# A change to a kernel

A Trainium2 kernel in raw Bass. Each change is traced through the code before it is run; then its result is given, and at the end why.

## The inputs

From the reference program:

~~~python
D_MODEL = 1024
BATCH = 1
SEQ = 256
DEPTH = 2
DEC_BATCH = 8
DEC_SEQ = 4
PAST_LEN = 1024
PAGE_SIZE = 128
N_AB = (DEPTH + 1) // 2
N_C = DEPTH // 2
MLA_HEADS = 8
Q_LORA = 384
KV_LORA = 256
NOPE_DIM = 64
ROPE_DIM = 32
QK_DIM = NOPE_DIM + ROPE_DIM
V_DIM = 64
ROPE_THETA = 10000.0
Q_BLOCK = 128
GLA_HEADS = 4
GLA_DK = 128
GLA_DV = 128
GLA_GATE_RANK = 16
GLA_TAU = 16.0
GLA_CHUNK = 64
S5_GROUP = 16
S5_GROUPS = D_MODEL // S5_GROUP
S5_STATE = 64
DT_MIN = 0.001
DT_MAX = 0.1
D_FF = 4 * D_MODEL
PLE_DIM = 256
EPS = 1e-6
IN_SPLITS = (Q_LORA, KV_LORA, ROPE_DIM, GLA_HEADS * GLA_DK, GLA_HEADS * GLA_DK,
             GLA_HEADS * GLA_DV, GLA_GATE_RANK, GLA_HEADS * GLA_DV)
IN_AB = sum(IN_SPLITS)
MIX_AB = MLA_HEADS * V_DIM + GLA_HEADS * GLA_DV
kernel_name = 'mla_gla_s5_hybrid_step'
~~~

The reference program's inputs, by name, type and shape:

~~~text
x_prompt: float32 [1, 256, 1024]
x_sample: float32 [8, 4, 1024]
cache_ckv: float32 [1, 80, 128, 256]
cache_kpe: float32 [1, 80, 128, 32]
state_gla: float32 [1, 8, 4, 128, 128]
state_s5_re: float32 [1, 8, 64, 64]
state_s5_im: float32 [1, 8, 64, 64]
page_table: int32 [8, 8]
p_prompt: float32 [2, 1, 256, 256]
p_sample: float32 [2, 8, 4, 256]
g_norm_ab: float32 [1, 1024]
w_in_ab: float32 [1, 1024, 2736]
g_qlat: float32 [1, 384]
w_uq: float32 [1, 384, 768]
g_kvlat: float32 [1, 256]
w_ukv: float32 [1, 256, 1024]
g_qh: float32 [1, 96]
g_kh: float32 [1, 96]
w_gla_a2: float32 [1, 16, 512]
b_gla_a: float32 [1, 512]
g_gla_o: float32 [1, 128]
w_out_ab: float32 [1, 1024, 1024]
g_norm_c: float32 [1, 1024]
s5_a_re: float32 [1, 64, 64]
s5_a_im: float32 [1, 64, 64]
s5_log_dt: float32 [1, 64]
s5_b_re: float32 [1, 64, 64, 16]
s5_b_im: float32 [1, 64, 64, 16]
s5_c_re: float32 [1, 64, 16, 64]
s5_c_im: float32 [1, 64, 16, 64]
s5_d: float32 [1, 1024]
w_glu: float32 [1, 1024, 2048]
g_norm_mlp: float32 [2, 1024]
w_up: float32 [2, 1024, 4096]
w_down: float32 [2, 4096, 1024]
g_norm_ple: float32 [2, 1024]
w_ple_gate: float32 [2, 1024, 1024]
w_ple_proj: float32 [2, 256, 1024]
~~~

## The kernel

This version passes the check below. Parts that the changes do not touch are left out, as marked.

~~~python
from contextlib import ExitStack
import numpy as np
# ... lines 3 to 8 stand in the diff
AX = mybir.AxisListType
P = 128
D, DB = 1024, 8
TP, NS, TS = 256, 8, 4
TN = NS * TS
T = TP + TN
H, NOPE, ROPE, VD = 8, 64, 32, 64
QK = NOPE + ROPE
QB, KB = 3, 2
# ... lines 18 to 23 left out
FB = 32
SB = 32
# ... lines 26 to 29 left out
RING = 5
UNIT = 2048
NEG = -1e30
UNITS = (["cq01", "cq2kv0", "kv1x"] + ["gq0", "gq1", "gk0", "gk1", "gv0", "gv1", "gr0", "gr1"]
         + [f"out{i}" for i in range(4)]
         + [f"up0_{i}" for i in range(16)] + [f"down0_{i}" for i in range(16)] + ["proj0"] + [f"gate0_{i}" for i in range(4)]
# ... lines 36 to 41 stand in the diff
        out[name] = (at, n)
        at += n
    return out, at
CONST, NCONST = lay([("ident", 128), ("tri", 128), ("tri4", 32), ("causal", 384), ("newmask", 32),
                     ("perm", 128), ("cosN", T), ("sinN", T), ("cosC", 256), ("sinC", 256), ("page4", 4),
                     ("seqmask", 8)])
PARAM, NPARAM = lay([("g_ab", 8), ("g_mlp0", 8), ("g_ple0", 8), ("g_c", 8), ("g_mlp1", 8), ("g_ple1", 8),
                     ("g_qlat", 3), ("g_kvlat", 2), ("g_qh", 1), ("g_kh", 1), ("g_kpe", 1), ("g_o", 1),
                     ("s5_d", 32), ("a_re", 32), ("a_im", 32), ("log_dt", 32)])
AB, NAB = lay([("wuq", QB * H * QK), ("wuk", KB * 512), ("wuv", KB * 512), ("cqn", QB * T), ("ckvn", KB * T),
# ... lines 52 to 54 left out
S5A, NS5 = lay([("Bre", SB * 128), ("Bim", SB * 128), ("Cre", SB * 5 * 32), ("Cim", SB * 5 * 32), ("toep", SB * 128),
                ("a2", FB * T), ("coef", 20 * 32)])
NARENA = max(NAB, NS5)
class Groups:
    def __init__(self):
        self.of = {}
        self.order = {"main": 0, "side": 0}
        self.freed = [0] * 8
    def add(self, name, kind, readers=1):
        n = self.order[kind]
        bank = n % 4 + (4 if kind == "side" else 0)
        self.of[name] = (kind, bank, n + 1, self.freed[bank], readers)
        self.order[kind] += 1
        self.freed[bank] += readers
def plan():
# ... lines 70 to 155 left out
    for L in range(2):
# ... lines 157 to 170 left out
        if L == 0:
# ... lines 172 to 175 left out
        for i in range(8):
            main(("down", L, i))
        side(("ss", 2 + 3 * L))
        for i in range(8):
            main(("proj", L, i))
            main(("gate", L, i), 1)
    return g
def program(nc, ins, outs):
    g = plan()
    ctx = ExitStack()
# ... lines 186 to 204 stand in the diff
            v = buf[:, offset:offset + size]
            if shape:
                keys = list(shape)
                v = v.rearrange("p (" + " ".join(keys) + ") -> p " + " ".join(keys), **{k: shape[k] for k in keys})
            return v
        ab = lambda name, **s: view(arena, *AB[name], **s)
        s5 = lambda name, **s: view(arena, *S5A[name], **s)
        cst = lambda name, **s: view(const, *CONST[name], **s)
        prm = lambda name, **s: view(par, *PARAM[name], **s)
        bc = lambda ap, shape: ap.broadcast_to(shape)
        h3 = view(hT, 0, DB * T, b=DB, t=T)
        n3 = view(nT, 0, DB * T, b=DB, t=T)
        sq3 = view(sq, 0, 4 * T, b=4, t=T)
        o1024, o96, o128, o1 = (ones[:, i * P:(i + 1) * P] for i in range(4))
        p3 = view(pT, 0, 2 * T, b=2, t=T)
        tA = tmp[:, 0:T]
        tB = tmp[:, T:2 * T]
# ... lines 222 to 255 left out
        at = kto
# ... lines 257 to 285 left out
        mix = n3
        Bre, Bim = s5("Bre", s=SB, i=4, c=32), s5("Bim", s=SB, i=4, c=32)
        Cre, Cim = s5("Cre", s=SB, i=5, c=32), s5("Cim", s=SB, i=5, c=32)
        toep = s5("toep", s=SB, i=4, c=32)
        a2 = s5("a2", f=FB, t=T)
        to0, a20, b0 = S5A["toep"][0], S5A["a2"][0], S5A["Bre"][0]
        braw = [view(arena, to0 + 512 * i, 512, s=SB, c=16) for i in range(2)]
# ... lines 293 to 298 stand in the diff
        rt = [view(arena, to + SB * JP * 2 + 1024 * i, 1024) for i in range(2)]
        vs0 = to + 3 * SB * JP
        vs = view(arena, vs0, 512, r=2, s=SB, b=NS)
        fin0 = vs0 + 512
        fin = view(arena, fin0, 64, r=2, s=SB)
        X = view(arena, b0, 2 * SB * 128, r=2, s=SB, j=128)
        x0v = view(pT, 0, 512, r=2, s=SB, b=NS)
        zq = [view(nT, 512 * i, 512, r=2, s=4, j=JP) for i in range(2)]
        zs = [view(nT, 1024 + 512 * i, 512, r=2, s=4, j=JP) for i in range(2)]
# ... lines 308 to 312 left out
        def sems(names):
            return [sem(n) for n in names.split()]
        (const_in, params_in, x_in, w_in, lin_in, p_in0, p_in1, kpe_in, table_in, wukT_in, s5raw_in, x0_in, stack_in,
         unstack_in, out_done) = sems("const_in params_in x_in w_in lin_in p_in0 p_in1 kpe_in table_in wukT_in s5raw_in x0_in "
                                      "stack_in unstack_in out_done")
        main_ready, side_ready, sumsq_step, atto_half, cpage_used = sems("main_ready side_ready sumsq_step atto_half cpage_used")
        dve_step, act_step = sems("dve_step act_step")
        (ones_set, ga_one, qbd_zero, s5_zero, toep_zero, sq_ready, n_ready, cqn_ready, ckvn_ready, kpeg_ready, kpe_squared, kper_ready, qh_ready, kh_ready,
# ... lines 321 to 332 stand in the diff
        page_in = [sem(f"page_in{i}") for i in range(4)]
        table2_in = sem("table2_in")
        cpage_in = [sem(f"cpage_in{i}") for i in range(SLOTS)]
        evacuated = [sem(f"evacuated{i}") for i in range(8)]
        block = ctx.enter_context(nc.Block())
        def result(eng, name):
            kind, bank, n = g.of[name][:3]
            eng.wait_ge(main_ready if kind == "main" else side_ready, n)
            return PS[bank]
        def bank_of(name):
            return evacuated[g.of[name][1]]
        def copied(eng, name, n=None):
            _, bank, _, before, readers = g.of[name]
            eng.wait_ge(evacuated[bank], before + (readers if n is None else n))
        def unit_done(u):
            n = UNITS[u]
            last = {"cq01": "cq1", "cq2kv0": "ckv0", "kv1x": "ga"}.get(n)
            if last is None:
                if n[:2] in ("gq", "gk", "gr"):
                    last = (n[:2], 2 * int(n[2]) + 1)
                elif n[:2] == "gv":
                    last = ("gv", int(n[2]), 2)
                elif n[:3] == "out":
                    last = ("out", 2 * int(n[3:]) + 1)
                elif n[:2] == "up":
                    last = ("up", int(n[2]), 2 * int(n[4:]) + 1)
                elif n[:4] == "down":
                    last = ("down", int(n[4]), int(n[6:]) // 2)
                elif n[:4] == "proj":
                    last = ("proj", int(n[4]), 7)
                elif n[:4] == "gate":
                    last = ("gate", int(n[4]), 2 * int(n[6:]) + 1)
                else:
                    last = ("glu_g", int(n[3:]))
            return g.of[last][2]
        def stack(eng, tokens):
            for i in tokens:
                for q in range(4):
                    eng.dma_start(ustk[32 * i:32 * i + 32].rearrange("p (b q) j -> p b q j", q=4)[:, :, q],
                                  n3[32 * q:32 * q + 32, :, i * J:(i + 1) * J]).then_inc(stack_in, 16)
        def unstack(eng, tokens):
            for i in tokens:
                for q in range(4):
                    eng.dma_start(n3[32 * q:32 * q + 32, :, i * J:(i + 1) * J],
                                  ustk[32 * i:32 * i + 32].rearrange("p (b q) j -> p b q j", q=4)[:, :, q]).then_inc(unstack_in, 16)
        @block.sync
        def _(sp):
# ... lines 380 to 383 left out
            def weights(lo, hi):
                for u in range(lo, hi):
                    if u >= RING:
                        sp.wait_ge(main_ready, unit_done(u - RING))
                    sp.dma_start(ring[u % RING][:, :], ins["stream"][u]).then_inc(unit_in[u % RING], 16)
            def page(n):
                return sp.value_load(table2[0:1, n:n + 1], min_val=0, max_val=POOL - 1)
            def page_pairs(lo, hi):
                for p in range(lo, hi):
                    if p >= 4:
                        sp.wait_ge(side_ready, g.of[("sc", p - 4)][2])
# ... lines 395 to 397 left out
            def value_pages(lo, hi):
                for n in range(lo, hi):
# ... lines 400 to 402 left out
                    if m >= 31:
                        sp.wait_ge(main_ready, g.of["ol0"][2])
                    sp.dma_start(cpages[:, n % SLOTS], ins["ckv"][bass.ds(page(n), 1)].rearrange("o p n -> (o p) n")).then_inc(cpage_in[n % SLOTS], 16)
            first = U["up0_0"] + 1
            weights(0, first)
            sp.wait_ge(table2_in, 16)
            sp.wait_ge(main_ready, g.of["kpss"][2])
# ... lines 410 to 418 left out
            sp.wait_ge(n_ready, 32)
# ... lines 420 to 425 left out
        def _(pool):
# ... lines 427 to 448 left out
            pool.wait_ge(main_ready, g.of[("att", H - 1)][2])
# ... lines 450 to 476 left out
            for i in range(8):
                pool.wait_ge(main_ready, g.of[("down", 0, i)][2])
            step = [0]
            def link(ins):
                step[0] += 1
                ins.then_inc(pool_step, 1)
                pool.wait_ge(pool_step, step[0])
# ... lines 484 to 498 left out
            n, at = 1, 1
            while n < JP:
# ... lines 501 to 509 left out
                at = 1 - at
            link(pool.tensor_copy(mag, bc(cf(4).unsqueeze(2), [P, SB, JP])))
            pool.memset(mag[:, :, 0:1], 0.0).then_inc(rotation_ready, 1)
            pool.wait_ge(main_ready, g.of[("proj", 0, 7)][2])
            pool.dma_start(pT[:, 0:512], ins["x0"]).then_inc(x0_in, 16)
            for i in range(8):
# ... lines 516 to 526 left out
                pool.tensor_copy(fin[:, :, blk], X[:, :, blk, JP]).then_inc(turned_back, 1)
            pool.wait_ge(states_ready, 1)
            pool.wait_ge(x_ready, 8)
            pool.dma_start(outs["s5_p"], arena[:, fin0:fin0 + 64]).then_inc(out_done, 16)
            pool.dma_start(outs["s5_s"], arena[:, vs0:vs0 + 512]).then_inc(out_done, 16)
            pool.dma_start(pT[:, :], ins["p"][1]).then_inc(p_in1, 16)
# ... lines 533 to 536 left out
        def _(pe):
            def bank(name):
                _, b, _, before, _ = g.of[name]
                if before:
                    pe.wait_ge(evacuated[b], before)
                return PS[b]
            def ready(ins, name):
                ins.then_inc(main_ready if g.of[name][0] == "main" else side_ready, 1)
            def unit(name):
                u = U[name]
                pe.wait_ge(unit_in[u % RING], 16 * (u // RING + 1))
                return ring[u % RING]
            def sumsq(k):
                ps = bank(("ss", k))
                for b in range(DB):
                    pe.wait_ge(sq_ready, 8 * k + b + 1)
                    mm = pe.matmul(ps[:, 0:T], o1024, sq3[:, b % 4], start=b == 0, stop=b == DB - 1)
                    if b == DB - 1:
# ... lines 555 to 560 stand in the diff
                for k in range(blocks):
                    if wait:
                        wait(k)
                    mm = pe.matmul(ps[base:base + m, 0:T], wv[:, k, col:col + m], rhs(k), start=first and k == 0, stop=last and k == blocks - 1)
                if last:
                    ready(mm, name)
            nk = lambda k: n3[:, k]
            def norm_wait(k):
                return lambda b: pe.wait_ge(n_ready, 8 * k + b + 1)
            pe.wait_ge(ones_set, 4)
            sumsq(0)
            w = unit("cq01")
            project("cq0", w, 0, P, 256, nk, norm_wait(0))
            project("cq1", w, P, P, 256, nk)
            w = unit("cq2kv0")
# ... lines 576 to 669 left out
            def values(h):
# ... lines 671 to 686 left out
            for q in range(4):
                for k in range(KB):
                    at = (q * KB + k) * 64
# ... lines 690 to 792 left out
            def weighted_values(c):
# ... lines 794 to 802 left out
                for n in range(32 * c, 32 * c + 32):
                    pe.wait_ge(cpage_in[n % SLOTS], 16 * (n // SLOTS + 1))
                    b, kk = n // NPG, n % NPG
                    for k in range(KB):
                        at = P * k + 32 * (b - 4 * c)
                        last = n == 32 * c + 31 and k == KB - 1
# ... lines 809 to 831 left out
            ready(mm, "oa")
            copied(pe, "oa")
            copied(pe, ("atto", 3))
            pe.wait_ge(gmix_ready, GH)
            for u in range(4):
                w = unit(f"out{u}")
                for c in range(2):
# ... lines 839 to 844 stand in the diff
                        project(("up", L, 2 * u + c), w, P * c, P, 256, nk, norm_wait(1 + 3 * L) if u == 0 and c == 0 else None)
                if L == 0:
                    s5_matrices()
                for i in range(8):
                    for half in range(2):
                        w = unit(f"down{L}_{2 * i + half}")
                        if i == 0:
                            for f in range(16 * half, 16 * half + 16):
                                copied(pe, ("up", L, f))
                        project(("down", L, i), w, 0, P, P, lambda k: a2[:, 16 * half + k], blocks=16, first=half == 0, last=half == 1)
            def s5_matrices():
                pe.wait_ge(b_copied, 16)
                pe.wait_ge(c_copied, 20)
                for i in range(8):
                    ps = bank(("G", i))
                    for s in range(4):
                        for n, (bm, cm) in enumerate(((Bre, Cre), (Bim, Cim))):
# ... lines 862 to 864 left out
                    ready(mm, ("G", i))
                for i in range(16):
                    ps = bank(("BT", i))
                    bm = (Bre, Bim)[i % 2]
                    for s in range(4):
                        mm = pe.transpose(ps[:, P * s:P * s + P], bm[:, 4 * (i // 2) + s].rearrange("p i c -> p (i c)"), ident)
# ... lines 871 to 877 stand in the diff
                    if i % 2 == 0:
                        w = unit(f"gate{L}_{i // 2}")
                    project(("gate", L, i), w, P * (i % 2), P, 256, nk, norm_wait(2 + 3 * L) if i == 0 else None)
            mlp(0)
# ... lines 882 to 888 left out
            pe.wait_ge(toep_d, 1)
# ... lines 890 to 897 left out
            def outputs(i):
# ... lines 899 to 902 left out
                pe.wait_ge(x_ready, i + 1)
# ... lines 904 to 908 left out
                ready(mm, ("y5", i))
            for i in range(-3, 8):
                if i + 3 < 8:
                    inputs(2 * i + 6)
# ... lines 913 to 923 stand in the diff
        def _(act):
            step = [0]
            def link(ins):
                step[0] += 1
                ins.then_inc(act_step, 1)
# ... lines 929 to 934 stand in the diff
                        copied(act, ("out", b) if k == 1 else ("down", k // 3, b))
                    else:
                        act.wait_ge(h_gated, 8 * (k - 3) + b + 1)
                    if b >= 4:
                        act.wait_ge(sumsq_step, 7 * k + b - 3)
                    act.activation(sq3[:, b % 4], h3[:, b], ACT.Square).then_inc(sq_ready, 1)
            def rsqrt(out, name, rows=P, scale=1.0):
                ps = result(act, name)
                link(act.activation(out, ps[0:rows, 0:T], ACT.Ln, scale=scale, bias=eps[0:rows, :]))
                act.activation(out, out, ACT.Exp, scale=-0.5).then_inc(bank_of(name), 1)
# ... lines 945 to 948 left out
            squares(0)
# ... lines 950 to 954 left out
            act.activation(kpen[64:96, :], ps[64:96, 0:T], ACT.Copy).then_inc(bank_of("kpe"), 1)
            ps = result(act, "ga")
            act.wait_ge(ga_one, 1)
            act.activation(ga[0:16, :], ps[0:16, 0:T], ACT.Copy).then_inc(bank_of("ga"), 1)
# ... lines 959 to 962 left out
            for i in range(GH):
                ps = result(act, ("gq", i))
                act.activation(gq[:, i], ps[:, 0:T], ACT.Copy, scale=float(GD) ** -0.5).then_inc(bank_of(("gq", i)), 1)
            act.wait_ge(kpe_in, 16 * NS * NPG)
            act.activation(kpesq.rearrange("p g k -> p (g k)"), ab("kpe"), ACT.Square).then_inc(ckpe_squared, 1)
            for i in range(GH):
                ps = result(act, ("gr", i))
                act.activation(gr[:, i], ps[:, 0:T], ACT.Exp, scale=-1.0).then_inc(bank_of(("gr", i)), 1)
# ... lines 971 to 981 left out
            for tt in range(2):
                ps = result(act, ("v", tt))
                act.activation(vtok[:, tt], ps[:, :], ACT.Copy).then_inc(bank_of(("v", tt)), 1)
            ps = result(act, "ctok")
            act.activation(ab("ctok")[0:TN, :], ps[0:TN, 0:256], ACT.Copy).then_inc(bank_of("ctok"), 1)
# ... lines 987 to 997 left out
            for h in range(H):
# ... lines 999 to 1005 left out
                if h >= 2:
                    if h % 2 == 0:
                        act.wait_ge(atto_half, h // 2)
                    else:
                        act.wait_ge(main_ready, g.of[("atto", (h - 2) // 2)][2])
                act.activation(pTt[:, h % 2], ps[:, 0:384], ACT.Copy).then_inc(bank_of(("attT", h)), 1)
            for tt in range(3):
# ... lines 1013 to 1017 left out
                act.activation(lgs[0:m, tt], lgs[0:m, tt], ACT.Ln, bias=1.0).then_inc(softplus_ready, 1)
# ... lines 1019 to 1022 left out
            act.activation(ebl, bT, ACT.Exp, scale=1 / 16).then_inc(decay_ready, 1)
            act.activation(kt, dT, ACT.Exp, scale=-1 / 16).then_inc(decay_ready, 1)
            act.activation(kd, kd, ACT.Exp, scale=1 / 16).then_inc(decay_ready, 1)
            act.wait_ge(decay_ready, 1)
            act.activation(qt, dT, ACT.Exp, scale=1 / 16).then_inc(decay_ready, 1)
            squared_keys(10, 13)
            for h in range(GH):
                ps = result(act, ("ktok", h))
                act.activation(ktok[:, h, 0:TP], ps[:, 0:TP], ACT.Copy).then_inc(bank_of(("ktok", h)), 1)
                act.activation(ktok[0:TN, h, TP:384], ps[0:TN, TP:384], ACT.Copy).then_inc(bank_of(("ktok", h)), 1)
# ... lines 1033 to 1041 left out
            def key_factors(c):
                r = ssq.rearrange("p (k b) h -> p k b h", b=NS)[:, :, 4 * c:4 * c + 4]
                act.wait_ge(ssq_ready, c + 1)
                link(act.activation(r, r, ACT.Ln, scale=1.0 / QK, bias=eps[:, :]))
                act.activation(r, r, ACT.Exp, scale=-0.5).then_inc(kfactor_ready, 1)
            def weights(c):
                copied(act, f"mB{c}")
                act.activation(S[:, :, 4 * c:4 * c + 4], S[:, :, 4 * c:4 * c + 4], ACT.Exp, scale=SCALE).then_inc(p_all, 1)
                new = ab("snew")[0:TN, P * c:P * c + P]
                act.activation(new, new, ACT.Exp, scale=SCALE).then_inc(p_all, 1)
            squared_keys(18, 19)
            key_factors(0)
            squared_keys(19, 22)
            weights(0)
            squared_keys(22, NP)
            key_factors(1)
            weights(1)
# ... lines 1059 to 1071 stand in the diff
            copied(act, "oa")
            act.wait_ge(out_done, 16 * (2 + GH))
            act.activation(cf(0), prm("log_dt"), ACT.Exp).then_inc(s5_exp, 1)
            relu(0, 0)
            relu(0, 1)
            act.wait_ge(s5_angle, 1)
            act.activation(cf(4), cf(1), ACT.Exp).then_inc(s5_sin, 1)
            act.activation(cf(5), cf(2), ACT.Sin).then_inc(s5_sin, 1)
            act.activation(cf(6), cf(2), ACT.Sin, scale=0.5).then_inc(s5_sin, 1)
            table_with_exp_and_ln()
            act.wait_ge(s5_zero, 1)
            for e in range(4):
# ... lines 1084 to 1087 left out
                for r, dst in enumerate((Bre, Bim)):
                    for half in range(2):
                        lo = 64 * half
                        act.activation(dst[lo:lo + 64, :, 3 - e, 16 * half:16 * half + 16], src[r][lo:lo + 64], ACT.Copy).then_inc(b_copied, 1)
            for e in range(5):
# ... lines 1093 to 1096 left out
                for r, dst in enumerate((Cre, Cim)):
                    for half in range(2):
                        lo = 64 * half
                        act.activation(dst[lo:lo + 64, :, e, 16 * half:16 * half + 16], src[r][lo:lo + 64], ACT.Copy,
                                       scale=1.0 if r == 0 else -1.0).then_inc(c_copied, 1)
# ... lines 1102 to 1104 left out
            for i in range(8):
                ps = result(act, ("G", i))
                copied(act, ("G", i), 2)
                for k in (2, 3):
                    act.activation(toep[32 * k:32 * k + 32, 4 * i:4 * i + 4, k:4], ps[0:32, :].rearrange("p (s i c) -> p s i c", s=4, i=4)[:, :, 0:4 - k],
                                   ACT.Copy).then_inc(bank_of(("G", i)), 1)
            for i in range(0, 16, 2):
                ps = result(act, ("BT", i))
                act.activation(Bre[:, 2 * i:2 * i + 4].rearrange("p s i c -> p (s i c)"), ps[:, :], ACT.Copy).then_inc(bank_of(("BT", i)), 1)
# ... lines 1114 to 1118 left out
            act.wait_ge(n_ready, 32)
            stack(act, range(2, 4))
            act.wait_ge(x0_in, 16)
            def sample_inputs(i):
                ps = result(act, ("v5", i))
                act.activation(vs[:, :, 2 * i:2 * i + 2], ps[:, 0:4 * J].rearrange("p (s r j) -> p r s j", s=2, r=2)[:, :, :, JP:J],
                               ACT.Copy).then_inc(bank_of(("v5", i)), 1)
            for i in range(-3, 8):
# ... lines 1127 to 1129 left out
                if i >= 0:
                    act.wait_ge(turned_back, i + 1)
                    act.activation(X[:, :, 4 * i:4 * i + 4, JP:J], x0v[:, :, 4 * i:4 * i + 4], ACT.Copy).then_inc(x_ready, 1)
                    ps = result(act, ("y5", i))
                    act.activation(ustk[:, 4 * i:4 * i + 4], ps[:, 0:4 * J].rearrange("p (s j) -> p s j", s=4), ACT.Gelu_apprx_tanh).then_inc(bank_of(("y5", i)), 1)
            for i in range(8):
# ... lines 1136 to 1149 stand in the diff
            V = nc.vector
            def link(ins):
                step[0] += 1
                ins.then_inc(dve_step, 1)
                dve.wait_ge(dve_step, step[0])
            def norm(k, gain):
                copied(dve, ("ss", k))
                for b in range(DB):
                    if k == 3:
                        o, x, r = n3[:, b].rearrange("p (i j) -> p j i", i=TS), h3[:, b].rearrange("p (j i) -> p j i", i=TS), rs[:, :].rearrange("p (j i) -> p j i", i=TS)
                    else:
                        o, x, r = n3[:, b], h3[:, b], rs[:, :]
                    V.scalar_tensor_tensor(o, x, gain[:, b:b + 1], r, ALU.mult, ALU.mult).then_inc(n_ready, 1)
# ... lines 1163 to 1165 left out
            for i in range(3):
                ps = result(dve, f"cq{i}")
                copied(dve, f"cq{i}", 1)
                V.tensor_scalar(cqn[:, i], ps[:, 0:T], prm("g_qlat")[:, i:i + 1], None, ALU.mult).then_inc(bank_of(f"cq{i}"), 1)
            for i in range(2):
                ps = result(dve, f"ckv{i}")
                copied(dve, f"ckv{i}", 1)
                V.tensor_scalar(ckvn[:, i], ps[:, 0:T], prm("g_kvlat")[:, i:i + 1], None, ALU.mult).then_inc(bank_of(f"ckv{i}"), 1)
            for name, n, x, done in (("cqss", QB, cqn, cqn_ready), ("ckvss", KB, ckvn, ckvn_ready)):
                copied(dve, name)
                V.tensor_tensor(x, x, bc((tA if n == QB else tB).unsqueeze(1), [P, n, T]), ALU.mult).then_inc(done, 1)
# ... lines 1177 to 1187 left out
            V.tensor_scalar(ab("kpe"), ab("kpe"), prm("g_kpe"), None, ALU.mult).then_inc(ckpe_scaled, 1)
            dve.wait_ge(ckpe_scaled, 1)
            kpc = ab("kpe", c=4, b=2, n=256)
            for c in range(4):
# ... lines 1192 to 1197 left out
                V.tensor_tensor(kpc[:, c], kpc[:, c], krt[:, c % 2], ALU.add).then_inc(ckpe_ready, 1)
# ... lines 1199 to 1204 left out
            for h in range(H):
                ps = result(dve, ("q", h))
                copied(dve, ("q", h), 1)
                V.tensor_scalar(qh[0:QK, h], ps[0:QK, 0:T], prm("g_qh")[0:QK], None, ALU.mult).then_inc(bank_of(("q", h)), 1)
            copied(dve, "kpe")
            V.tensor_scalar(kh[64:96, 0], kpen[64:96, :], prm("g_kh")[64:96], None, ALU.mult).then_inc(kpeg_ready, 1)
            for h in range(H):
                ps = result(dve, ("k", h))
                copied(dve, ("k", h), 1)
                V.tensor_scalar(kh[0:NOPE, h], ps[0:NOPE, 0:T], prm("g_kh")[0:NOPE], None, ALU.mult).then_inc(bank_of(("k", h)), 1)
            cosN, sinN = cst("cosN")[64:96], cst("sinN")[64:96]
            dve.wait_ge(const_in, 16)
            for h in range(H):
                ps = result(dve, ("qrot", h))
                V.tensor_tensor(tA[64:96], ps[64:96, 0:T], sinN, ALU.mult).then_inc(bank_of(("qrot", h)), 1)
# ... lines 1220 to 1226 left out
            V.tensor_tensor(tA[64:96], ps[64:96, 0:T], sinN, ALU.mult).then_inc(bank_of("krot"), 1)
# ... lines 1228 to 1234 left out
            V.tensor_tensor(kh[64:96], r96[64:96], bc(tB[64:96].unsqueeze(1), [32, H, T]), ALU.mult).then_inc(kh_ready, 1)
# ... lines 1236 to 1248 left out
            for h in range(H):
                V.tensor_tensor(snew[0:TN, :, h], ps[0:TN, TN * h:TN * h + TN].rearrange("p (b t) -> p b t", t=TS), nm, ALU.add).then_inc(bank_of("snew"), 1)
            def key_sums(lo, hi):
                for p in range(lo, hi):
                    b, k = p // 4, 2 * (p % 4)
                    for j in range(2):
                        copied(dve, ("ke", p, j))
                        V.tensor_reduce(ssq[:, (k + j) * NS + b], ksq[:, j], AX.X, ALU.add).then_inc(ksum_ready, 1)
# ... lines 1257 to 1311 left out
            for h in range(GH):
                for c in range(NCH):
                    name = ("gs", h, c % 2)
                    ps = result(dve, name)
                    add = ps[:, P * (c // 2):P * (c // 2) + P]
                    if c == 0:
                        V.tensor_copy(st[:, h, 0], add).then_inc(bank_of(name), 1)
                    else:
                        copied(dve, ("gs", h, 1 - c % 2), (c + 1) // 2)
                        V.scalar_tensor_tensor(st[:, h, c], st[:, h, c - 1], ebl[:, h, GC * c + GC - 1:GC * c + GC], add,
                                               ALU.mult, ALU.add).then_inc(bank_of(name), 1)
            for h in range(GH):
                if h >= 1:
                    dve.wait_ge(side_ready, g.of[("su", h - 1, 1)][2])
# ... lines 1326 to 1329 left out
                V.tensor_scalar(ogt[:, h], ps[:, 0:T], prm("g_o"), None, ALU.mult).then_inc(bank_of(("go", h)), 1)
# ... lines 1331 to 1336 left out
                for c in range(2):
                    ps = result(dve, ("su", h, c))
                    V.tensor_tensor(s0[h % 2][:, 4 * c:4 * c + 4], s0[h % 2][:, 4 * c:4 * c + 4], ps[:, :].rearrange("p (b v) -> p b v", v=GD),
                                    ALU.add).then_inc(bank_of(("su", h, c)), 1)
            def four(x, c):
                return x[:, :, 4 * c:4 * c + 4]
            def key_squares(c):
                last = ("sc", 16 * c + 15)
                copied(dve, last)
                dve.wait_ge(ksum_ready, 32 * c + 32)
                ss = ssq.rearrange("p (k b) h -> p k b h", b=NS)
                kp = kpss.rearrange("p (k b) -> p k b", b=NS)
                V.tensor_tensor(four(ss, c), four(ss, c), bc(four(kp, c).unsqueeze(3), [P, NPG, 4, H]), ALU.add).then_inc(ssq_ready, 1)
# ... lines 1350 to 1364 left out
            def less_maxima(c):
                ps = result(dve, f"mB{c}")
                Sc = four(S, c).rearrange("p k b c -> p k (b c)")
                V.tensor_tensor(Sc, Sc, bc(ps[:, 0:P].unsqueeze(1), [P, NPG, P]), ALU.subtract).then_inc(bank_of(f"mB{c}"), 1)
                new = ab("snew")[0:TN, P * c:P * c + P]
                V.tensor_tensor(new, new, ps[0:TN, 0:P], ALU.subtract).then_inc(bank_of(f"mB{c}"), 1)
            def over_sums(c):
                ps = result(dve, f"l{c}")
                r = rl[:, 4 * c:4 * c + 4]
                V.reciprocal(r, ps[:, 0:P].rearrange("p (b h t) -> p b h t", b=4, h=H)).then_inc(bank_of(f"l{c}"), 1)
# ... lines 1375 to 1390 left out
            key_squares(1)
            scaled_scores(1)
            maxima(1)
            less_maxima(1)
# ... lines 1395 to 1402 stand in the diff
                for i in which:
# ... lines 1404 to 1416 stand in the diff
                    if permuted:
                        h, x = h.rearrange("p (j i) -> p i j", i=TS), e.rearrange("p (i j) -> p i j", i=TS)
                    V.tensor_tensor(h, h, x, ALU.add).then_inc(h_gated, 1)
            add_to_h([("out", i) for i in range(8)])
            norm(1, prm("g_mlp0"))
            def s5_prepare():
# ... lines 1423 to 1426 left out
                are, aim = prm("a_re"), prm("a_im")
                t0, t1 = tA[:, 0:32], tA[:, 32:64]
                tt = lambda o, a, b, op: link(V.tensor_tensor(o, a, b, op))
# ... lines 1430 to 1465 left out
                def cmul(out, x, cr, ci, done):
# ... lines 1467 to 1472 left out
                    V.tensor_tensor(out[1], t16[0], t16[1], ALU.add).then_inc(done, 1)
# ... lines 1474 to 1504 left out
            w.then_inc(toep_d, 1)
# ... lines 1506 to 1512 left out
            dve.wait_ge(rotation_ready, 1)
            dve.wait_ge(stack_in, 256)
            for i in range(8):
# ... lines 1516 to 1528 left out
                V.tensor_tensor(z[:, 0], z[:, 0], zt[:, 0], ALU.add)
                link(V.tensor_tensor(z[:, 1], z[:, 1], zt[:, 1], ALU.subtract))
                if i >= 2:
                    dve.wait_ge(turned_back, i - 1)
                flat = lambda x: x.rearrange("p s j -> p (s j)")
                for r in range(2):
                    w = V.tensor_tensor_scan(flat(zs[i % 2][:, r]), flat(mag[:, 4 * i:4 * i + 4]), flat(z[:, r]), 0.0, ALU.mult, ALU.add)
                    if r == 0:
                        link(w)
                w.then_inc(scan_ready, 1)
            M = coef[:, 16 * 32:20 * 32].rearrange("p (o r s) -> p o r s", o=2, r=2)
            dve.wait_ge(turned_back, 8)
            for i in range(12, 16):
                copied(dve, ("v5", i), 1)
            for o in range(2):
# ... lines 1544 to 1556 stand in the diff
        at, n = CONST[name]
        c[rows, at:at + n] = a
    p = np.arange(P)
    put("ident", slice(None), np.eye(P))
    put("tri", slice(None), (p[:, None] <= p[None, :]) & (p[:, None] // GC == p[None, :] // GC))
# ... lines 1562 to 1567 left out
    half = ROPE // 2
    perm = np.zeros((P, P))
    for j in range(0, P, ROPE):
        for m in range(half):
# ... lines 1572 to 1587 left out
def arrays(a):
    a = {k: np.asarray(v) for k, v in a.items()}
    f = np.float32
    def blocks(w):
# ... lines 1592 to 1598 left out
    at = np.cumsum([0, 384, 256, 32, 512, 512, 512, 16, 512])
# ... lines 1600 to 1614 left out
    glu = a["w_glu"][0]
# ... lines 1616 to 1660 left out
def kernel(**inputs):
# ... lines 1662 to 1665 left out
    ins = {k: nc.dram_tensor(f"in_{k}", v.shape, mybir.dt.from_np(v.dtype), kind="ExternalInput").ap() for k, v in data.items()}
# ... lines 1667 to 1680 left out
~~~

## The check

Each version is built for the chip and then run in the instruction-level simulator with its race detector on. The run must end, and the outputs must be finite and agree with the reference within bounds. A version can fail by a data race, a semaphore race, a deadlock, NaN or inf, wrong values, a read of memory that it has not written, or a refusal by the build. The simulator fills memory that was never written with NaN and refuses most reads of bytes that still belong to an earlier tile. The race detector takes semaphore waits and drains, with what follows from them, as order. Queue order serves between TensorE's matmuls and transposes, except in the row-tile case below; on another engine it does not order a compute instruction's write after an earlier compute instruction's read, whatever the distance. It also counts as data races, when nothing orders them, two engines on one PSUM bank and 32-partition quadrant, reads included; two matmuls from different row tiles of one tiling mode into one bank and quadrant; and two Pool instructions in which different Q7 cores both read or both write the same 16 partitions, the cores being counted from each operand's start partition. A wait on an engine's compute instruction covers its earlier compute instructions. Most reads of SBUF or PSUM bytes last written under another tensor's name are refused, padding included.

## Change 1, to the kernel above

~~~diff
--- before.py
+++ after.py
@@ -3,6 +3,7 @@
 import concourse.bass as bass
 from concourse import mybir
 F32 = mybir.dt.float32
+F32R = mybir.dt.float32r
 I32 = mybir.dt.int32
 ALU = mybir.AluOpType
 ACT = mybir.ActivationFunctionType
@@ -36,6 +37,8 @@
          + [f"glu{i}" for i in range(8)]
          + [f"up1_{i}" for i in range(16)] + [f"down1_{i}" for i in range(16)] + ["proj1"] + [f"gate1_{i}" for i in range(4)])
 U = {n: i for i, n in enumerate(UNITS)}
+SPLIT = U["glu0"]
+HI = 5
 def lay(sizes):
     at, out = 0, {}
     for name, n in sizes:
@@ -186,19 +189,26 @@
     with ctx:
         sb = lambda name, n, dt=F32: ctx.enter_context(nc.sbuf_tensor(name, [P, n], dt))
         sem = lambda name: ctx.enter_context(nc.semaphore(name))
-        ring = [sb(f"ring{i}", UNIT) for i in range(RING)]
+        shared = [(f"ring{i}", UNIT) for i in range(RING)] + [("nT", DB * T), ("pT", 2 * T), ("arena", NARENA)]
+        with ExitStack() as names:
+            inside, used = ([("a2hi", FB * T)] + [(f"hi{i}", UNIT) for i in range(HI)] + [("nhi", DB * T), ("phi", 2 * T)]), S5A["Bre"][0]
+            assert used == 0
+            used = sum(size for _, size in inside)
+            inside += [("between", S5A["a2"][0] - used), ("a2lo", FB * T)]
+            assert inside[-2][1] > 0
+            split = {n: names.enter_context(nc.sbuf_tensor(f"{n}_split", [P, size], F32R)) for n, size in shared[:-1] + inside}
+        whole = {n: sb(n, size) for n, size in shared}
+        ring = [whole[f"ring{i}"] for i in range(RING)]
+        nT, pT, arena = whole["nT"], whole["pT"], whole["arena"]
         hT = sb("hT", DB * T)
-        nT = sb("nT", DB * T)
         sq = sb("sq", 4 * T)
         rs = sb("rs", T)
         const = sb("const", NCONST)
         par = sb("par", NPARAM)
         ones = sb("ones", 4 * P)
-        pT = sb("pT", 2 * T)
         eps = sb("eps", 1)
         table = sb("table", NS * NPG, I32)
         table2 = sb("table2", NS * NPG, I32)
-        arena = sb("arena", NARENA)
         tmp = sb("tmp", 600)
         PS = [ctx.enter_context(nc.psum_tensor(f"ps{i}", [P, 512], F32)) for i in range(8)]
         def view(buf, offset, size, **shape):
@@ -293,6 +303,15 @@
         craw = [view(arena, to0 + 1024 + 512 * i, 512, s=SB, c=16) for i in range(2)]
         cur = [view(arena, to0 + 2048 + 512 * i, 512, s=SB, c=16) for i in range(2)]
         t16 = [view(arena, to0 + 3072 + 512 * i, 512, s=SB, c=16) for i in range(2)]
+        a2hi = view(split["a2hi"], 0, FB * T, f=FB, t=T)
+        a2lo = view(split["a2lo"], 0, FB * T, f=FB, t=T)
+        nlo = view(split["nT"], 0, DB * T, b=DB, t=T)
+        plo = view(split["pT"], 0, 2 * T, b=2, t=T)
+        lo_parts = [split[f"ring{i}"] for i in range(RING)]
+        hi_parts = [split[f"hi{i}"][:, :] for i in range(HI)]
+        nhi = view(split["nhi"], 0, DB * T, b=DB, t=T)
+        phi = view(split["phi"], 0, 2 * T, b=2, t=T)
+        as_whole = lambda ap: ap.bitcast(F32)
         ustk = view(arena, a20, SB * J, s=SB, j=J)
         to = a20 + SB * J
         rcos, rsin, mag = (view(arena, to + SB * JP * i, SB * JP, s=SB, j=JP) for i in range(3))
@@ -321,12 +340,12 @@
          qbd_ready, qpe_ready, negmax_ready, p_exp, p_ready, softplus_ready, lg_ready, diff_ready, decay_ready, gla_ready,
          vmask_ready, gmix_ready, ckpe_squared, ckpe_scaled, ckpe_ready, m_ready, diag_ready, p_all, states_ready, ksum_ready, ssq_ready, kfactor_ready,
          gate_exp, h_gated, s5_exp, s5_sin, s5_lambda, s5_angle, b_power, c_power, b_copied, c_copied, pow_done, x_start, scan_ready,
-         pool_step, rotation_ready, turned_back, toep_d, x_ready) = sems(
+         hi_ready, unit_split, n_hi, n_split, a_hi, a_split, p_hi, p_split, gate_ready, pool_step, rotation_ready, turned_back, toep_d, x_ready) = sems(
             "ones_set ga_one qbd_zero s5_zero toep_zero sq_ready n_ready cqn_ready ckvn_ready kpeg_ready kpe_squared kper_ready qh_ready kh_ready "
             "qbd_ready qpe_ready negmax_ready p_exp p_ready softplus_ready lg_ready diff_ready decay_ready gla_ready "
             "vmask_ready gmix_ready ckpe_squared ckpe_scaled ckpe_ready m_ready diag_ready p_all states_ready ksum_ready ssq_ready kfactor_ready "
             "gate_exp h_gated s5_exp s5_sin s5_lambda s5_angle b_power c_power b_copied c_copied pow_done x_start scan_ready "
-            "pool_step rotation_ready turned_back toep_d x_ready")
+            "hi_ready unit_split n_hi n_split a_hi a_split p_hi p_split gate_ready pool_step rotation_ready turned_back toep_d x_ready")
         unit_in = [sem(f"unit_in{i}") for i in range(RING)]
         s0_in = [sem(f"s0_in{i}") for i in range(2)]
         s0_out = [sem(f"s0_out{i}") for i in range(2)]
@@ -555,6 +574,25 @@
                         ready(mm, ("ss", k))
                     else:
                         mm.then_inc(sumsq_step, 1)
+            def split_unit(name):
+                u = U[name]
+                pe.wait_ge(unit_split, u - SPLIT + 1)
+                return hi_parts[(u - SPLIT) % HI], lo_parts[u % RING]
+            def project_split(name, w, col, width, rhs, wait=None, blocks=DB, last=True, first=True):
+                ps = bank(name) if first else PS[g.of[name][1]]
+                wh, wl = (x[:, 0:blocks * width].rearrange("p (k n) -> p k n", n=width) for x in w)
+                for k in range(blocks):
+                    if wait:
+                        wait(k)
+                    xh, xl = rhs(k)
+                    pe.matmul(ps[:, 0:T], wh[:, k, col:col + P], xh, start=first and k == 0, stop=False)
+                    pe.matmul(ps[:, 0:T], wh[:, k, col:col + P], xl, start=False, stop=False)
+                    mm = pe.matmul(ps[:, 0:T], wl[:, k, col:col + P], xh, start=False, stop=last and k == blocks - 1)
+                if last:
+                    ready(mm, name)
+            nsplit = lambda k: (nhi[:, k], nlo[:, k])
+            def split_wait(k):
+                return lambda b: pe.wait_ge(n_split, 8 * k + b + 1)
             def project(name, w, col, m, width, rhs, wait=None, base=0, off=0, blocks=DB, last=True, first=True):
                 ps = bank(name) if first else PS[g.of[name][1]]
                 wv = w[:, off:off + blocks * width].rearrange("p (k n) -> p k n", n=width)
@@ -839,6 +877,18 @@
                     project(("out", 2 * u + c), w, P * c, P, 256, nk)
             def mlp(L):
                 sumsq(1 + 3 * L)
+                if L == 1:
+                    for u in range(16):
+                        w = split_unit(f"up{L}_{u}")
+                        for c in range(2):
+                            project_split(("up", L, 2 * u + c), w, P * c, 256, nsplit, split_wait(1) if u == 0 and c == 0 else None)
+                    for i in range(8):
+                        for half in range(2):
+                            w = split_unit(f"down{L}_{2 * i + half}")
+                            project_split(("down", L, i), w, 0, P, lambda k: (a2hi[:, 16 * half + k], a2lo[:, 16 * half + k]),
+                                          (lambda k: pe.wait_ge(a_split, 16 * half + k + 1)) if i == 0 else None,
+                                          blocks=16, first=half == 0, last=half == 1)
+                    return
                 for u in range(16):
                     w = unit(f"up{L}_{u}")
                     for c in range(2):
@@ -871,7 +921,16 @@
                     ready(mm, ("BT", i))
             def ple(L):
                 sumsq(2 + 3 * L)
-                pe.wait_ge(p_in1 if L else p_in0, 16)
+                if L == 1:
+                    wp = split_unit(f"proj{L}")
+                    pe.wait_ge(p_split, 1)
+                    for i in range(8):
+                        project_split(("proj", L, i), wp, P * i, D, lambda k: (phi[:, k], plo[:, k]), blocks=2)
+                        if i % 2 == 0:
+                            w = split_unit(f"gate{L}_{i // 2}")
+                        project_split(("gate", L, i), w, P * (i % 2), 256, nsplit, split_wait(2) if i == 0 else None)
+                    return
+                pe.wait_ge(p_in0, 16)
                 wp = unit(f"proj{L}")
                 for i in range(8):
                     project(("proj", L, i), wp, P * i, P, D, lambda k: p3[:, k], blocks=2)
@@ -913,11 +972,10 @@
                     inputs(2 * i + 7)
                 if i >= 0:
                     outputs(i)
-            pe.wait_ge(unstack_in, 256)
             for i in range(8):
-                w = unit(f"glu{i}")
-                project(("glu_a", i), w, 0, P, 256, nk)
-                project(("glu_g", i), w, P, P, 256, nk)
+                w = split_unit(f"glu{i}")
+                project_split(("glu_a", i), w, 0, 256, nsplit, split_wait(0) if i == 0 else None)
+                project_split(("glu_g", i), w, P, 256, nsplit)
             mlp(1)
             ple(1)
         @block.scalar
@@ -929,6 +987,8 @@
                 act.wait_ge(act_step, step[0])
             def squares(k):
                 for b in range(DB):
+                    square(k, b)
+            def square(k, b):
                     if k == 0:
                         act.wait_ge(x_in, 16)
                     elif k in (1, 2, 5):
@@ -1059,13 +1119,32 @@
             def relu(L, i):
                 ps = result(act, ("up", L, i))
                 act.activation(a2[:, i], ps[:, 0:T], ACT.Relu).then_inc(bank_of(("up", L, i)), 1)
-            def gates(base, names):
+            parts = [0]
+            def hi_unit(u):
+                while parts[0] <= min(u - SPLIT, len(UNITS) - 1 - SPLIT):
+                    v = parts[0]
+                    parts[0] += 1
+                    act.wait_ge(unit_in[(v + SPLIT) % RING], 16 * ((v + SPLIT) // RING + 1))
+                    if v >= HI:
+                        act.wait_ge(main_ready, unit_done(v + SPLIT - HI))
+                    act.activation(hi_parts[v % HI], ring[(v + SPLIT) % RING][:, :], ACT.Copy).then_inc(hi_ready, 1)
+            def n_hi_parts(wait):
+                for b in range(DB):
+                    wait(b)
+                    act.activation(nhi[:, b], n3[:, b], ACT.Copy).then_inc(n_hi, 1)
+            def gates(base, names, unit_of=None):
                 for i in range(8):
                     n = base + i
+                    if unit_of:
+                        hi_unit(unit_of(i) + 2)
                     ps = result(act, names[i])
                     if n >= 2:
                         act.wait_ge(h_gated, n - 1)
-                    act.activation((tA, tB)[n % 2], ps[:, 0:T], ACT.Exp, scale=-1.0).then_inc(bank_of(names[i]), 1)
+                    e = (tA, tB)[n % 2]
+                    act.activation(e, ps[:, 0:T], ACT.Exp, scale=-1.0).then_inc(bank_of(names[i]), 1)
+                    copied(act, names[i])
+                    link(act.activation(e, e, ACT.Ln, bias=1.0))
+                    act.activation(e, e, ACT.Exp, scale=-1.0).then_inc(gate_ready, 1)
             squares(1)
             rsqrt(rs[:, :], ("ss", 1))
             act.wait_ge(params_in, 16)
@@ -1136,14 +1215,33 @@
                 copied(act, ("y5", i))
             unstack(act, range(2, 4))
             table_with_exp_and_ln()
-            gates(8, [("glu_g", i) for i in range(8)])
+            hi_unit(U["glu2"])
+            act.wait_ge(unstack_in, 256)
+            n_hi_parts(lambda b: None)
+            gates(8, [("glu_g", i) for i in range(8)], lambda i: U[f"glu{i}"])
             squares(4)
             rsqrt(rs[:, :], ("ss", 4))
+            n_hi_parts(lambda b: act.wait_ge(n_ready, 32 + b + 1))
+            def a_hi_part(i):
+                copied(act, ("up", 1, i))
+                act.activation(a2hi[:, i], a2[:, i], ACT.Copy).then_inc(a_hi, 1)
             for i in range(FB):
+                hi_unit(U["up1_0"] + i // 2 + 2)
                 relu(1, i)
-            squares(5)
+                if i:
+                    a_hi_part(i - 1)
+            a_hi_part(FB - 1)
+            act.wait_ge(p_in1, 16)
+            act.activation(phi, p3, ACT.Copy).then_inc(p_hi, 1)
+            for i in range(8):
+                hi_unit(U["down1_0"] + 2 * i + 3)
+                if i < 4:
+                    square(5, i)
+            for i in range(4, 8):
+                square(5, i)
             rsqrt(rs[:, :], ("ss", 5))
-            gates(16, [("gate", 1, i) for i in range(8)])
+            n_hi_parts(lambda b: act.wait_ge(n_ready, 40 + b + 1))
+            gates(16, [("gate", 1, i) for i in range(8)], lambda i: U[f"gate1_{i // 2}"])
         @block.vector
         def _(dve):
             step = [0]
@@ -1395,8 +1493,8 @@
             over_sums(1)
             ps = result(dve, "oa")
             V.tensor_copy(mix[:, 0:4, TP:T], ps[:, 0:128].rearrange("p (k t) -> p k t", k=4)).then_inc(bank_of("oa"), 1)
-            def add_to_h(names):
-                for i, n in enumerate(names):
+            def add_to_h(names, at=0):
+                for i, n in enumerate(names, at):
                     ps = result(dve, n)
                     V.tensor_tensor(h3[:, i], h3[:, i], ps[:, 0:T], ALU.add).then_inc(bank_of(n), 1)
             def up(L, which):
@@ -1404,13 +1502,40 @@
                     ps = result(dve, ("up", L, i))
                     copied(dve, ("up", L, i), 1)
                     V.tensor_tensor(a2[:, i], a2[:, i], ps[:, 0:T], ALU.mult).then_inc(bank_of(("up", L, i)), 1)
-            def gated(base, values, gates, permuted=False):
+            parts = [0]
+            def lo_unit(u):
+                while parts[0] <= min(u - SPLIT, len(UNITS) - 1 - SPLIT):
+                    v = parts[0]
+                    parts[0] += 1
+                    dve.wait_ge(hi_ready, v + 1)
+                    x = ring[(v + SPLIT) % RING]
+                    V.tensor_tensor(lo_parts[(v + SPLIT) % RING][:, :], x[:, :], as_whole(hi_parts[v % HI]), ALU.subtract).then_inc(unit_split, 1)
+            def n_lo(k, b):
+                dve.wait_ge(n_hi, 8 * k + b + 1)
+                V.tensor_tensor(nlo[:, b], n3[:, b], as_whole(nhi[:, b]), ALU.subtract).then_inc(n_split, 1)
+            def norm_split(k, gain, use):
+                copied(dve, ("ss", k))
+                for b in range(DB + 1):
+                    if b < DB:
+                        V.scalar_tensor_tensor(n3[:, b], h3[:, b], gain[:, b:b + 1], rs[:, :], ALU.mult, ALU.mult).then_inc(n_ready, 1)
+                    if b:
+                        n_lo(use, b - 1)
+            def up_split(i):
+                if i < FB:
+                    lo_unit(U["up1_0"] + i // 2 + 2)
+                    ps = result(dve, ("up", 1, i))
+                    copied(dve, ("up", 1, i), 1)
+                    V.tensor_tensor(a2[:, i], a2[:, i], ps[:, 0:T], ALU.mult).then_inc(bank_of(("up", 1, i)), 1)
+                if i:
+                    dve.wait_ge(a_hi, i)
+                    V.tensor_tensor(a2lo[:, i - 1], a2[:, i - 1], as_whole(a2hi[:, i - 1]), ALU.subtract).then_inc(a_split, 1)
+            def gated(base, values, gates, permuted=False, unit_of=None):
                 for i in range(8):
+                    if unit_of:
+                        lo_unit(unit_of(i) + 2)
                     e = (tA, tB)[(base + i) % 2]
                     ps = result(dve, values[i])
-                    copied(dve, gates[i])
-                    link(V.tensor_scalar(e, e, 1.0, None, ALU.add))
-                    link(V.reciprocal(e, e))
+                    dve.wait_ge(gate_ready, base + i + 1)
                     V.tensor_tensor(e, e, ps[:, 0:T], ALU.mult).then_inc(bank_of(values[i]), 1)
                     copied(dve, values[i])
                     h, x = h3[:, i], e
@@ -1544,13 +1669,21 @@
                 link(V.tensor_tensor(xt[:, o], x0v, bc(M[:, o].unsqueeze(3), [P, 2, SB, NS]), ALU.mult))
             link(V.tensor_tensor(vs, vs, xt[:, :, 0], ALU.add))
             V.tensor_tensor(vs, vs, xt[:, :, 1], ALU.add).then_inc(states_ready, 1)
-            gated(8, [("glu_a", i) for i in range(8)], [("glu_g", i) for i in range(8)], permuted=True)
-            norm(4, prm("g_mlp1"))
+            lo_unit(U["glu2"])
+            for b in range(DB):
+                n_lo(0, b)
+            gated(8, [("glu_a", i) for i in range(8)], [("glu_g", i) for i in range(8)], permuted=True, unit_of=lambda i: U[f"glu{i}"])
+            norm_split(4, prm("g_mlp1"), 1)
             dve.wait_ge(out_done, 16 * (2 + GH + 2))
-            up(1, range(FB))
-            add_to_h([("down", 1, i) for i in range(8)])
-            norm(5, prm("g_ple1"))
-            gated(16, [("proj", 1, i) for i in range(8)], [("gate", 1, i) for i in range(8)])
+            for i in range(FB + 1):
+                up_split(i)
+            dve.wait_ge(p_hi, 1)
+            V.tensor_tensor(plo, p3, as_whole(phi), ALU.subtract).then_inc(p_split, 1)
+            for i in range(8):
+                lo_unit(U["down1_0"] + 2 * i + 3)
+                add_to_h([("down", 1, i)], i)
+            norm_split(5, prm("g_ple1"), 2)
+            gated(16, [("proj", 1, i) for i in range(8)], [("gate", 1, i) for i in range(8)], unit_of=lambda i: U[f"gate1_{i // 2}"])
 def constants():
     c = np.zeros((P, NCONST), np.float32)
     def put(name, rows, a):
~~~

### Trace

1. Hunks in order.
- `F32R`, `SPLIT = U["glu0"]`, `HI = 5`: constants.
- Allocation: float32r names over ring, nT, pT and arena, released, then the float32 names allocated again.
- Views: `a2hi`, `a2lo`, `nlo`, `plo`, `lo_parts`, `hi_parts`, `nhi`, `phi`, `as_whole`.
- Semaphores: nine new ones, including `hi_ready`, `unit_split`, `n_hi`, `n_split`, `gate_ready`.
- PE: `project_split` with three matmuls per block, in glu, `mlp(1)` and `ple(1)`; waits on `unstack_in`, `p_in1` and `copied(pe, ("up", L, f))` go from those paths.
- ACT: `square`, `hi_unit`, `n_hi_parts`, `a_hi_part`; the sigmoid is finished by Ln and Exp.
- DVE: `lo_unit`, `n_lo`, `norm_split`, `up_split`; `gated` waits on `gate_ready`.

2. Do the two sets of names cover the same bytes? `shared` begins with ring, nT, pT in both passes, and arena follows. In arena elements, Bre is 0, Bim 4096, Cre 8192, Cim 13312, toep 18432 and a2 22528. Inside, a2hi is 0..9216 and the five hi parts end at 19456. nhi ends at 21760, phi at 22336, and `between` is 192. Thus a2lo starts at 22528, exactly a2, and ends at 31744, before coef. The sizes are multiples of 32 bytes, and the temporary names are released before the second set, so no space is added.

3. What lived under the hi parts? X is 0..8192, Cre, Cim and toep are above it; PE reads them up to y5. ACT reaches `hi_unit(U["glu2"])` only after `result(act, ("y5", i))` for all eight, and a wait on a PE instruction covers earlier ones. Pool's reads of X end at `turned_back`, which ACT also waits for.
The location of `xt` is left out. DVE fills it after `turned_back` 8, when y5 of block 7 can still read X, Cre and toep, so the passing code cannot have it there without a further order. ustk, mag, vs and fin lie at 22528 and above, outside these parts.

4. Is each byte read under its last writer's name? Ring: DMA writes `ring`, ACT reads `ring`, DVE reads `ring` and writes `ring_split`, PE reads `ring_split`. The next DMA rewrites all 2048 columns. nT: unstack or the norm writes `nT`, ACT and DVE read it, DVE writes `nT_split`, PE reads that; the next norm rewrites all eight blocks. a2 and pT follow the same pattern. The hi parts are read by DVE through a bitcast of the same tensor. No old-name read of overwritten bytes follows.

5. Ring and hi slots. Unit v in hi slot v % 5 waits `unit_done(v + SPLIT - HI)`. For v=5 (glu5) that is `("glu_g", 0)`. PE read that unit after `unit_split` 1, DVE produced it after `hi_ready` 1, and ACT produced that after `unit_in`. One main_ready wait therefore orders PE, DVE and ACT reads before both the new DMA and the new hi copy. The per-slot DMA semaphore receives its next increment only after that, so no wait is met by two increments.

6. Can the lookahead lock up in glu? ACT trip i takes unit i+2, needing glu i-3: trip 3 needs glu0, trip 7 needs glu4. ACT has by then emptied gates up to i-1 and DVE has what it needs to add them. DVE asks for the same unit after ACT's copy. `h_gated` asks only for the add two trips back. At the start ACT issues its own unstack before waiting `unstack_in` 256. SP's lines 420 to 425 are left out, but the old PE waited for all unstacks before glu0, so SP could not place its unstack behind a wait for glu0. It closes.

7. The `up` loop, trip 0: ACT relu 0, DVE multiplies 0. Trip 1: ACT relu 1, then `copied(act, ("up", 1, 0))` and a_hi 1; DVE multiplies 1, then waits a_hi 1 and writes a2lo 0. Trip 30 takes unit up1_0+17, which is down1_1. Trip 32 on DVE writes a2lo 31, a_split 32. At unit u ACT needs unit u-3, whose last product is up 2u-5, while relus to 2u-1 are already issued. No cycle.
DVE's read of its own a2 product is ordered by its bank increment, ACT's wait and `a_hi`. The in-place a2lo also follows ACT's read.

8. `down`: ACT trip 0 takes down units 2 and 3, needing up units 13 and 14. Trip 1 takes 4 and 5, needing down 0, whose two units were split in the up loop. Trip 2 takes 6 and 7, needing down 0 and down 1; units 2 and 3 were split at trip 0. Trip 7 takes proj1 and gate1_0, needing units 11 and 12, so downs 5 and 6; unit 13 was split at trip 5.
Would `square(5, i)` block too early? For i<4 it waits only for DVE's add of down i, and DVE trip i needs hi parts ACT has already made. Squares 4 to 7, which need sumsq steps, come after all hi parts. Had they stayed in the first loop, PE's sumsq(5), behind down 7, would have closed a cycle.

9. Is the relu still safe over vs and fin? They begin at 30976, which is a2 block 29. up 29 needs the bank of up 25 emptied by DVE, and DVE empties it only after `out_done`. ustk is covered by `unstack_in`, mag and rcos by the chain through DVE's gated adds.

10. Norm counts. `norm` has run four times by `n_ready` 32, so 32+b+1 and 40+b+1 match norms 4 and 5. n_hi and n_split go 8, 16, 24, matching uses 0, 1, 2. Overwriting nT in norm 4 follows `copied(dve, ("ss", 4))`; the sumsq stands after glu on PE, so nlo and nhi reads are finished. DVE's norm-to-n_lo dependency returns through ACT's `n_ready` wait and `n_hi`. It closes.

11. pT: Pool loads p after `states_ready` and `x_ready` 8. ACT waits `p_in1`, writes phi; DVE waits `p_hi`; PE waits `p_split`. DVE's read of the load follows through ACT.

12. Gate arithmetic: Exp, wait on its bank increment, linked Ln with bias 1, then Exp with scale -1 gives 1/(1+exp(-x)). `gate_ready` values are base+i+1 with bases 8 and 16 printed; the base-0 calls for layer 0 are left out, and h_gated's count implies base 0. `copied` asks the same count DVE previously waited for. The buffer's next write waits h_gated. The Trainium skill's ScalarE page has exp and ln in one set and says each ACTIVATE affected needs its table loaded; `table_with_exp_and_ln()` precedes glu's gates.

13. Operands and values: every split matmul has K=128, M=128, N=288, both operands float32r, output from partition 0 in one bank. The PSUM page says the group's first matmul must clear the bits: only the first hi×hi has start, with hi×lo, lo×hi and the second down half accumulating. The omitted lo×lo is second order. Rounding on a float32r write is not described by the Trainium skill; if it did not happen, lo would be zero and accuracy would rest on float32r alone. That is the chief remaining uncertainty, with the builder's float32r rules.

14. Forecast: no printed line leaves an access unordered or a wait unmet. The riskiest new access is ACT's hi copy over Cre, Cim and toep, closed by the y5 waits; the riskiest wait chain is down, closed by placing squares 4 to 7 after the last hi_unit. A pass is expected.

Verdict before the run: it passes the check (chance of passing: 80 in 100).

### Result

The version passed the check.

## Why change 1 passed

A near version deadlocked:

~~~text
DeadlockException: Deadlock detected!
simulate(): machine quiescent with 18 timeline(s) still parked — deadlock:
  core 0 I-11500: parked on SemWait { wait: SyncWait { sync_type: semaphore, id: 171, ant_name: Some("hi_ready"), wait_mode: sem_ge_imm, wait_value: Some(37), wait_reg: None }, receive_overhead_ns: 7 }
  core 0 I-2136: parked on SemWait { wait: SyncWait { sync_type: semaphore, id: 115, ant_name: Some("main_ready"), wait_mode: sem_ge_imm, wait_value: Some(281), wait_reg: None }, receive_overhead_ns: 0 }
[cut]
~~~

From that version to this one:

~~~diff
--- before.py
+++ after.py
@@ -1236,4 +1236,7 @@
             for i in range(8):
                 hi_unit(U["down1_0"] + 2 * i + 3)
+                if i < 4:
+                    square(5, i)
+            for i in range(4, 8):
                 square(5, i)
             rsqrt(rs[:, :], ("ss", 5))
~~~

The easiest place to break was the down loop, where ACT both makes the `hi` parts and squares `h`. From `b >= 4`, `square(5, b)` waits `sumsq_step` 7*5+b-3, so 36 at b=4. PE's `sumsq(5)` gives that increment, and on PE it stands after down 7.

In the near version trip 4 took units up to v=35 (`U["down1_0"] + 2 * i + 3`, with `down1_0` at v=24). ACT then stopped in `square(5, 4)` with `hi_ready` at 36. DVE's trip 5 calls `lo_unit` for v=36, `down1_12`, and waits `hi_ready` 37, the value printed for I-11500. PE needs that unit split for down 6, so it reaches neither down 7 nor `sumsq(5)`. The cycle is closed. The `main_ready` 281 wait is likely SP's, held for down 6; the message names no engine.

`if i < 4:` keeps only squares without a `sumsq_step` wait in the loop. Each waits `copied` for down i, which needs only units ACT has already made. Squares 4 to 7 follow trip 7, when v=41 is reached and every down unit has its `hi` part. The rule is from the code: an in-order engine must issue what a waited signal depends on before that wait.

The trace in hindsight. Step 8 decided it: it named squares 4 to 7 and the cycle through `sumsq(5)` that the near run shows. Two statements are false. Step 8 says these squares "come after all hi parts", and step 14 places them "after the last hi_unit". Trip 7 ends at v=41, `gate1_0`; v=42 to 44, `gate1_1` to `gate1_3`, are made later in `gates(16, ...)`. This is harmless, because PE runs `sumsq(5)` before the gate projections.

Step 3 on `xt`, step 6 on SP's tail, step 9 on `J` and `JP`, and step 12 on the layer-0 base rested on left-out lines. The pass settles these for the simulator, along with step 13's doubts about float32r build rules and accuracy; how a float32r write rounds on a chip is not run.

To carry over. When one in-order engine both prepares operands ahead for another and does work that waits on that consumer's later progress, list every operand the awaited signal still needs and check that each is issued before the wait, trip by trip.
